# A change to a kernel

A Trainium2 kernel in raw Bass. Each change is traced through the code before it is run; then its result is given, and at the end why.

## The inputs

From the reference program:

~~~python
D_MODEL = 1024
BATCH = 1
SEQ = 128
DEPTH = 2
DEC_BATCH = 1
DEC_SEQ = 128
PAST_LEN = 128
GRID_W = 64
N_EVEN = (DEPTH + 1) // 2
N_ODD = DEPTH // 2
N_DIR = 2
HY_W = D_MODEL // 2
HY_ORDER = 2
HY_BANDS = 16
HY_EMB = 1 + 2 * HY_BANDS
HY_FF = 64
ML_W = D_MODEL // 2
ML_HEADS = 4
ML_HD = ML_W // ML_HEADS
ML_CHUNK = 64
EVEN_IN = 3 * HY_W + 4 * ML_W + N_DIR * 2 * ML_HEADS
ATT_HEADS = 16
ATT_HD = D_MODEL // ATT_HEADS
ATT_KV = 4
ATT_G = ATT_HEADS // ATT_KV
WINDOW = 128
QBLOCK = 128
ROPE_BASE = 10000.0
ODD_IN = (ATT_HEADS + 2 * ATT_KV) * ATT_HD
D_FF = 2816
N_EXPERTS = 8
TOP_K = 2
EPS = 1e-6
NEG = -1e30
kernel_name = "hyena_mlstm_swa_moe_diffusion_step"
~~~

The reference program's inputs, by name, type and shape:

~~~text
x_prompt: float32 [1, 128, 1024]
x_sample: float32 [1, 128, 1024]
state_C: float32 [1, 1, 2, 4, 128, 128]
state_n: float32 [1, 1, 2, 4, 128]
state_m: float32 [1, 1, 2, 4]
cache_k: float32 [1, 1, 4, 128, 64]
cache_v: float32 [1, 1, 4, 128, 64]
c: float32 [1, 1024]
c_ctx: float32 [1024]
norm1_g: float32 [2, 1024]
norm2_g: float32 [2, 1024]
w_ada: float32 [2, 1024, 6144]
b_ada: float32 [2, 6144]
ev_w_in: float32 [1, 1024, 3600]
ev_conv: float32 [1, 3, 1536]
hy_w1: float32 [1, 33, 64]
hy_b1: float32 [1, 64]
hy_w2: float32 [1, 64, 64]
hy_b2: float32 [1, 64]
hy_w3: float32 [1, 64, 2048]
hy_freq: float32 [1, 2, 64]
hy_d: float32 [1, 2, 512]
ml_b_gate: float32 [1, 2, 2, 4]
ml_norm_g: float32 [1, 4, 128]
ev_w_out: float32 [1, 1024, 1024]
ff_w1: float32 [1, 1024, 2816]
ff_w3: float32 [1, 1024, 2816]
ff_w2: float32 [1, 2816, 1024]
at_w_qkv: float32 [1, 1024, 1536]
at_q_g: float32 [1, 64]
at_k_g: float32 [1, 64]
at_sink: float32 [1, 16]
at_w_out: float32 [1, 1024, 1024]
moe_w_router: float32 [1, 1024, 8]
moe_b_router: float32 [1, 8]
moe_w1: float32 [1, 8, 1024, 2816]
moe_w3: float32 [1, 8, 1024, 2816]
moe_w2: float32 [1, 8, 2816, 1024]
~~~

## The kernel

This version passes the check below. Parts that the changes do not touch are left out, as marked.

~~~python
from contextlib import ExitStack
import concourse.bass as bass
import numpy as np
from concourse import mybir
# ... lines 5 to 10 stand in the diff
D = 1024
KD = D // P
G = 2
T = 128
HW = 512
# ... lines 16 to 18 left out
FF = 2816
NE = 8
QH, KV, AHD = 16, 4, 64
# ... lines 22 to 29 stand in the diff
RND = float(1.5 * 2 ** 23)
CONST_COLS = {}
def _columns():
    at = 0
# ... lines 34 to 41 left out
def constants():
    c = np.zeros((P, NCONST), np.float64)
    def put(name, a):
        at, n = CONST_COLS[name]
# ... lines 46 to 91 left out
def trunk(nc, a, o):
    with ExitStack() as ctx:
        ctx.enter_context(nc.allow_non_contiguous_dma(reason="vectors of at most 4 KB into columns"))
        def sb(name, shape, dt=F32):
            return ctx.enter_context(nc.sbuf_tensor(name, shape, dt))
# ... lines 97 to 109 stand in the diff
        modc = sb("modc", [P, 2, 6, KD, G])
        ngc = sb("ngc", [P, 4, KD])
        sca = sb("sca", [P, 4, KD, G])
# ... lines 113 to 122 left out
        hyw1 = sb("hyw1", [33, 64])
        nst = sb("nst", [P, 16])
# ... lines 125 to 130 stand in the diff
        ident = C("ident")
        def ar(at, n):
            return arena[:, at:at + n]
# ... lines 134 to 162 left out
        cv = ar(9728, 256)
        Pb = [ar(9984, 1536), ar(11520, 1536)]
# ... lines 165 to 177 stand in the diff
        slot = [sem(f"slot{i}_filled") for i in range(RING)]
        tile_used = sem("tile_used")
# ... lines 180 to 214 left out
        hT_a = sem("hT_by_act")
        hT_d = sem("hT_by_dve")
# ... lines 217 to 246 left out
        gbm = sem("gate_broadcast_made")
        gbt = sem("gate_broadcast_taken")
# ... lines 249 to 269 left out
        r_ok = sem("router_tables")
        hr_mm = sem("token_rows_turned")
# ... lines 272 to 284 stand in the diff
        w_in = a["ev_w_in"][0]
        def kmaj(w, c0, n=TW):
            return w[:, c0:c0 + n].rearrange("(k p) n -> p k n", p=P)
        base_q, base_v, base_o, base_g = 3 * HW, 3 * HW + 2 * HW, 3 * HW + 3 * HW, 3 * HW + 4 * HW
        stream = [kmaj(a["w_ada"][0], TW * i) for i in range(24)]
        stream += [kmaj(w_in, base_g, 16)]
        stream += [kmaj(w_in, base_q + TW * i) for i in range(4)]
        stream += [kmaj(w_in, base_v + TW * i) for i in range(2)]
        stream += [kmaj(w_in, base_o + TW * i) for i in range(2)]
# ... lines 294 to 326 stand in the diff
        def _(sp):
            for n, src in enumerate(stream):
# ... lines 329 to 351 stand in the diff
        @block.gpsimd
        def _(pool):
# ... lines 354 to 395 left out
        def _(eng):
            sc = nc.scalar
            n_chain = [0]
            def link(ins):
                n_chain[0] += 1
                ins.then_inc(act, 1)
                eng.wait_ge(act, n_chain[0])
# ... lines 403 to 409 left out
            def stage_row(i):
# ... lines 411 to 413 left out
                sc.copy(stage[:, i % 2, :], bank[ada_bank(i)][0:2, 0:TW]).then_inc(ada_stg, 1)
            def norm_root(i):
# ... lines 416 to 422 left out
                sc.activation(rt[:, 2 * i:2 * i + 2], ssq[:, 2 * i:2 * i + 2], ACT.Sqrt, bias=C("eps"),
                              scale=1.0 / D).then_inc(n_rt, 1)
            def take_turned(s, norm):
                for half in range(2):
                    eng.wait_ge(turned, 4 * s + half + 1)
# ... lines 428 to 430 left out
                    for j in range(4):
                        k = 4 * half + j
                        src = bank[4 + half][:, P * j:P * j + P]
# ... lines 434 to 440 left out
                    ins.then_inc(hT_a, 1)
            def gate_rows_out(s):
# ... lines 443 to 454 stand in the diff
                    n = 0 if i == 5 else 1
                    eng.wait_ge(f_arg, n + 1)
                    sc.activation(sinb[0:64, 4 + n, :], sinb[0:64, 3, :], ACT.Sin).then_inc(f_sin, 1)
# ... lines 458 to 462 left out
                if i >= 18:
                    q = i - 18
                    eng.wait_ge(f_spec, q + 1)
                    sc.copy(spec[:, q // 3, q % 3, :], bank[4 + q % 2][:, :]).then_inc(f_spt, 1)
# ... lines 467 to 469 left out
            def take_proj(j, fn):
                eng.wait_ge(tile_used, (IN0 + j if j < 15 else QKV0 + j - 15) + 1)
# ... lines 472 to 523 left out
            for d in range(NDIR):
                eng.wait_ge(cs_ok, d + 1)
                sc.copy(cout[:, d, :], bank[4 + d][:, :]).then_inc(cs_t, 1)
            sc.copy(sml[:, 240:248], bank[3][:, 288:296]).then_inc(cs_t, 1)
            eng.wait_ge(hs_q, 1)
            sc.activation(sml[:, 40:48], sml[:, 32:40], ACT.Sqrt, bias=C("eps"), scale=1.0 / HD).then_inc(hs_r, 1)
# ... lines 530 to 533 left out
            for i in range(36, 48):
                stage_row(i)
# ... lines 536 to 546 stand in the diff
            for i in range(6):
                take_proj(15 + i, cols_of(qkv, TW * i))
# ... lines 549 to 563 left out
            for v in range(KV):
# ... lines 565 to 568 left out
                for i in range(12):
                    part, h = i // 4, i % 4
                    at = 8 * v + 4 * (part > 0) + h
# ... lines 572 to 581 left out
            sc.activation(rw[:, 16:32], rw[:, 16:32], ACT.Exp).then_inc(r_e, 1)
            for q in range(4):
# ... lines 584 to 620 stand in the diff
        @block.vector
        def _(eng):
            v_ = nc.vector
            n_chain = [0]
            def link(ins):
                n_chain[0] += 1
                ins.then_inc(dve, 1)
                eng.wait_ge(dve, n_chain[0])
# ... lines 629 to 696 left out
            def gate_source(s):
                l, part = s // 2, 2 + 3 * (s % 2)
                for g in range(G):
                    ins = v_.tensor_copy(Gb[:, g, :].rearrange("p (k n) -> p k n", k=KD),
                                         bc(modc[:, l, part, :, g], P))
                ins.then_inc(gbs, 1)
# ... lines 703 to 823 left out
            for r in range(2):
                A, B, Dd = spec[:, r, 0, :], spec[:, r, 1, :], spec[:, r, 2, :]
                for g in range(G):
# ... lines 827 to 836 left out
                    v_.tensor_tensor(t_[:, 2, :], t_[:, 2, :], t_[:, 3, :], ALU.add).then_inc(fz_ok, 1)
                for g in range(G):
                    eng.wait_ge(iz_mm, 2 * r + g + 1)
                    dst = xn[:, g, 0:HW] if r else u[:, g, 0:HW]
# ... lines 841 to 843 left out
            for g in range(G):
                eng.sem_inc(rows_ok, 1)
            take_turned(1, None)
            eng.wait_ge(iz_mm, 4)
# ... lines 848 to 867 stand in the diff
                link(v_.tensor_tensor(tmpf[:, q % 2, :], bank[4 + q][:, :], Gb[:, g, c], ALU.mult))
                link(v_.tensor_tensor(x[:, g, c], x[:, g, c], tmpf[:, q % 2, :], ALU.add))
            eng.sem_inc(resid, 1)
# ... lines 871 to 875 left out
            wide = ar(3072, 1280)
# ... lines 877 to 882 left out
            for g in range(G):
# ... lines 884 to 891 left out
                if g:
                    half = qkv[:, 1, 0:1280].rearrange("p (h a b n) -> p h a b n", a=2, b=2, n=16)
# ... lines 894 to 972 left out
            place = rw[:, 88:108].rearrange("p (g e) -> p g e", g=G)
# ... lines 974 to 993 left out
            eng.sem_inc(r_sel, 1)
# ... lines 995 to 1008 left out
            eng.sem_inc(y_a, 1)
            eng.sem_inc(y_d, 1)
# ... lines 1011 to 1055 stand in the diff
        @block.tensor
# ... lines 1057 to 1063 stand in the diff
                n = i if i < 24 else ADA1 + i - 24
                landed(n)
# ... lines 1066 to 1072 left out
                ins.then_inc(tile_used, 1)
            def ada_cols(i):
                l, at = i // 24, i % 24
# ... lines 1076 to 1081 left out
            for i in range(24):
# ... lines 1083 to 1087 left out
                if i == 3:
                    eng.wait_ge(ld_h, 16 * 6)
                    mm(bank[3][0:64, 0:P], hyw1[:], C("zt", 33), True, True).then_inc(f_mm, 1)
# ... lines 1091 to 1114 left out
            def turn_rows(s):
                for q in range(4):
                    g, half = q // 2, q % 2
# ... lines 1118 to 1123 left out
            def wait_hT(s):
                eng.wait_ge(hT_a, 2 * (s + 1))
                eng.wait_ge(hT_d, 2 * (s + 1))
            def rows_of(dst, n, width=TW, k8=None):
                for g in range(G):
                    for k in range(KD):
                        w = tile(n)[:, k, :] if k8 is None else k8[:, k, :]
                        ins = mm(dst[:, width * g:width * g + width], hT[:, k, T * g:T * g + T], w, k == 0, k == KD - 1)
                return ins
            def proj(j, n, kind):
# ... lines 1134 to 1137 left out
                if kind == "cols":
                    for h in range(2):
                        for k in range(KD):
# ... lines 1141 to 1147 stand in the diff
            eng.wait_ge(f_spt, 6)
            turn_rows(0)
# ... lines 1150 to 1239 left out
            for r in range(2):
                for g in range(G):
# ... lines 1242 to 1244 left out
                    mm(bank[5 + 2 * g][:, :], C("fsn"), u[:, g, 0:HW], True, True).then_inc(fz_mm, 1)
                    fill(36 + 6 * r + g)
                for g in range(G):
                    eng.wait_ge(fz_ok, 2 * r + g + 1)
                    mm(bank[1 + 2 * g][:, :], C("ic"), hyT[g][:, 0, :], True, False)
                    mm(bank[1 + 2 * g][:, :], C("is"), hyT[g][:, 2, :], False, True).then_inc(iz_mm, 1)
# ... lines 1251 to 1261 left out
            def out_proj(n0, s, w0):
                wait_hT(s)
                for i in range(4):
# ... lines 1265 to 1267 left out
                        eng.wait_ge(ro_t, n - 1)
                    rows_of(bank[n % 2], w0 + i).then_inc(tile_used, 1)
# ... lines 1270 to 1318 stand in the diff
                proj(15 + i, QKV0 + i, "rows")
            for q in range(4):
# ... lines 1321 to 1329 left out
            for q in range(3):
                for v in range(KV):
                    src = (kd[:, q, v] if q < 2 else ckd[:, v]).rearrange("p d n -> p (d n)")
# ... lines 1333 to 1379 left out
            rows_of(bank[0], None, NE, msm[:, 0:64].rearrange("p (k n) -> p k n", k=KD)).then_inc(r_mm, 1)
# ... lines 1381 to 1390 left out
            mm(bank[1][:, 8:16], ones[:, :], sel[:, 0, :], False, True)
            mm(bank[1][:, 16:24], ones[:, :], sel[:, 0, :], True, False)
# ... lines 1393 to 1463 stand in the diff
        "at_k_g", "at_sink", "at_w_out", "moe_w_router", "moe_b_router", "moe_w1", "moe_w3", "moe_w2"]
_OUTS = [("y_prompt", (1, T, D)), ("y_sample", (1, T, D)), ("C", (1, 1, NDIR, NH, HD, HD)), ("n", (1, 1, NDIR, NH, HD)),
         ("m", (1, 1, NDIR, NH)), ("k", (1, 1, KV, T, AHD)), ("v", (1, 1, KV, T, AHD))]
def kernel(**inputs):
# ... lines 1468 to 1470 left out
    arrays, ins, outs = {}, {}, {}
# ... lines 1472 to 1474 left out
        ins[name] = nc.dram_tensor(f"in_{name}", arr.shape, mybir.dt.from_np(arr.dtype), kind="ExternalInput").ap()
    for name, shape in _OUTS:
        outs[name] = nc.dram_tensor(f"out_{name}", shape, F32, kind="ExternalOutput").ap()
# ... lines 1478 to 1480 left out
~~~

## The check

Each version is built for the chip and then run in the instruction-level simulator with its race detector on. The run must end, and the outputs must be finite and agree with the reference within bounds. A version can fail by a data race, a semaphore race, a deadlock, NaN or inf, wrong values, a read of memory that it has not written, or a refusal by the build. The simulator fills memory that was never written with NaN and refuses most reads of bytes that still belong to an earlier tile.

## Change 1, to the kernel above

~~~diff
--- before.py
+++ after.py
@@ -5,6 +5,7 @@
 ALU = mybir.AluOpType
 ACT = mybir.ActivationFunctionType
 F32 = mybir.dt.float32
+F32R = mybir.dt.float32r
 I32 = mybir.dt.int32
 AX = mybir.AxisListType.X
 P = 128
@@ -22,8 +23,12 @@
 ROWS = 40
 TW = 256
 RING = 11
-NFT = FF // P
+RAW = 4
+SPL = 3
 NCH = FF // TW
+NFW = 3 * NCH
+HALFK = KD // 2
+XB = 4
 EPS = 1e-6
 NEG = -1e30
 TWO_PI = 2.0 * np.pi
@@ -97,13 +102,12 @@
         def sem(name):
             return ctx.enter_context(nc.semaphore(name))
         bank = [ctx.enter_context(nc.psum_tensor(f"bank{i}", [P, 512], F32)) for i in range(8)]
-        ring = sb("ring", [P, RING, 2048])
+        raw = sb("raw", [P, RAW, 2048])
         cst = sb("cst", [P, NCONST])
         x = sb("x", [P, G, D])
         hT = sb("hT", [P, KD, G * T])
         xn = sb("xn", [P, G, D])
         Gb = sb("Gb", [P, G, D])
-        arena = sb("arena", [P, 16896])
         stage = sb("stage", [2, 2, TW])
         condT = sb("condT", [P, KD, G])
         modb = sb("modb", [P, 2, 48])
@@ -125,6 +129,19 @@
         msm = sb("msm", [P, 96])
         mlx = sb("mlx", [ROWS, 2])
         flag = sb("flag", [1, 1], I32)
+        SPARE = (RING - RAW - 2 * SPL) * 2048
+        with nc.sbuf_tensor("raw_more", [P, RING - RAW, 2048], F32) as raw_more, \
+                nc.sbuf_tensor("arena", [P, 16896], F32) as arena:
+            pass
+        w_hi = sb("w_hi", [P, SPL, 2048], F32R)
+        w_lo = sb("w_lo", [P, SPL, 2048], F32R)
+        sb("spare", [P, SPARE])
+        x_hi = sb("x_hi", [P, KD, G * T], F32R)
+        x_lo = sb("x_lo", [P, KD, G * T], F32R)
+        sb("arena_low", [P, 12800 - 4096])
+        g_hi = sb("g_hi", [P, 2, TW], F32R)
+        g_lo = sb("g_lo", [P, 2, TW], F32R)
+        sb("arena_high", [P, 16896 - 12800 - 4 * TW])
         def C(name, rows=P):
             at, n = CONST_COLS[name]
             return cst[0:rows, at:at + n]
@@ -165,13 +182,12 @@
         PTb = [ar(13056, 1536), ar(14592, 1536)]
         qkg = ar(16128, 128)
         sinkb = ar(16256, 16)
-        xg = [ar(2048 * i, 2048).rearrange("p (k n) -> p k n", k=KD) for i in range(2)]
-        Psel = [ar(4096 + 512 * i, 512).rearrange("p (g n) -> p g n", g=G) for i in range(2)]
-        PselT = [ar(5120 + 512 * i, 512).rearrange("p (s n) -> p s n", s=2) for i in range(2)]
-        ys = ar(6144, 2048).rearrange("p (s n) -> p s n", s=2)
+        Psel = [ar(4096 + 256 * i, 256).rearrange("p (g n) -> p g n", g=G) for i in range(2)]
+        PselT = [ar(5120 + 256 * i, 256) for i in range(2)]
+        ys = ar(6144, 1024)
         acc = ar(8192, 2048).rearrange("p (g n) -> p g n", g=G)
         sa = [ar(10240 + 256 * i, 256) for i in range(2)]
-        gT = [ar(10752 + 256 * i, 256) for i in range(2)]
+        grow = [ar(10752 + 256 * i, 256) for i in range(2)]
         tmpf = ar(11264, 1024).rearrange("p (i n) -> p i n", i=2)
         rw = ar(12288, 512)
         tmpr = ar(14848, 1024).rearrange("p (i n) -> p i n", i=2)
@@ -272,13 +288,19 @@
         hr_t = sem("token_rows_taken")
         p_ok = sem("selector_built")
         gj = sem("gather_ready")
-        gj_t = sem("gather_taken")
+        gj_t = sem("selector_turned_taken")
+        x_h = sem("input_high_parts")
+        x_l = sem("input_low_parts")
         cb = sem("combine_ready")
         cb_t = sem("combine_taken")
-        h_mm = sem("even_hidden_ready")
+        hi_ok = sem("weight_high_parts")
+        lo_ok = sem("weight_low_parts")
+        split_used = sem("split_tile_used")
         h_sa = sem("hidden_silu")
         h_g = sem("hidden_gated")
-        h_w2 = sem("even_hidden_used")
+        h_t = sem("hidden_turned")
+        gh_ok = sem("hidden_high_parts")
+        gl_ok = sem("hidden_low_parts")
         y_a = sem("ffn_taken_by_act")
         y_d = sem("ffn_taken_by_dve")
         fin = sem("output_rows")
@@ -294,33 +316,55 @@
         stream += [kmaj(w_in, TW * i) for i in range(6)]
         stream += [kmaj(a["w_ada"][1], TW * i) for i in range(24)]
         stream += [kmaj(a["ev_w_out"][0], TW * i) for i in range(4)]
-        for c in range(NCH):
-            stream += [kmaj(a["ff_w1"][0], TW * c), kmaj(a["ff_w3"][0], TW * c),
-                       a["ff_w2"][0][TW * c:TW * c + TW, :].rearrange("(j p) n -> p j n", p=P)]
-        stream += [kmaj(a["at_w_qkv"][0], TW * i) for i in range(6)]
-        stream += [kmaj(a["at_w_out"][0], TW * i) for i in range(4)]
-        NPRE = len(stream)
-        assert NPRE % RING == 0 and (3 * NCH) % RING == 0
-        IN0, ADA1, WOUT, FF0 = 24, 39, 63, 67
-        QKV0, AOUT = FF0 + 3 * NCH, FF0 + 3 * NCH + 6
+        NA = len(stream)
+        late = [kmaj(a["at_w_qkv"][0], TW * i) for i in range(6)]
+        late += [kmaj(a["at_w_out"][0], TW * i) for i in range(4)]
+        IN0, ADA1, WOUT = 24, 39, 63
+        QKV0, AOUT = NA, NA + 6
+        GATHERS = NE + 1
+        MOE0 = NFW + len(late)
+        assert XB * NFW % RAW == 0 and XB * NFW % SPL == 0 and NFW % SPL == 0 and NE % XB == 0
+        def place_of(n):
+            if n < NA:
+                s, more = n % RING, 16 * (n // RING + 1)
+            else:
+                s, more = late_at(n - NA + NFW)
+            return (raw[:, s, :] if s < RAW else raw_more[:, s - RAW, :]), slot[s], more
+        def late_at(j):
+            s = j % RAW
+            return s, 16 * len(range(s, NA, RING)) + 32 * (j // RAW + 1)
         def tile(n, k=KD):
-            return ring[:, n % RING, :].rearrange("p (k n) -> p k n", k=k)
+            return place_of(n)[0].rearrange("p (k n) -> p k n", k=k)
         def ada_bank(i):
             return i % 2 if i < 24 else 0
-        FFN0 = (0, FF0, 0, FF0 % RING)
-        def expert_counts(p, par):
-            return (p * (2 * NCH) + NCH * (1 + par), p * (6 * NCH) + (NPRE + 3 * NCH * par),
-                    p * (2 * NFT) + NFT * (1 + par), 0)
-        def wait_hidden(eng, f, t):
-            if t % 2 == 0:
-                eng.wait_ge(h_mm, f[0] + (t // 2 + 1))
-            else:
-                eng.wait_ge(tile_used, f[1] + (3 * (t // 2) + 2))
-        def wait_down(eng, f, t):
-            if t % 2 == 0:
-                eng.wait_ge(h_w2, f[0] + (t // 2 + 1))
-            else:
-                eng.wait_ge(tile_used, f[1] + (3 * (t // 2) + 3))
+        FFN0 = (G, None, 0, 0, 0)
+        def expert(p, i, r):
+            e = r * NE + i
+            return (1, p, G * NCH + NCH * e, NFW * (1 + e), MOE0 + NFW * e)
+        def plus(p, step, n):
+            return n if p is None else p * step + n
+        def n_unit(f, c, g=0):
+            return plus(f[1], XB * NCH, f[2] + f[0] * c + g + 1)
+        def n_split(f, i):
+            return plus(f[1], XB * NFW, f[3] + i + 1)
+        def at_a(c):
+            return 3 * c - (c > 0)
+        def at_b(c):
+            return 3 * c + (c == 0)
+        def at_w(c):
+            return min(3 * c + 4, NFW - 1)
+        def order():
+            for c in range(NCH):
+                yield "A", c
+                yield "B", c
+                if c:
+                    yield "W", c - 1
+            yield "W", NCH - 1
+        for n_, (kind_, c_) in enumerate(order()):
+            assert n_ == {"A": at_a, "B": at_b, "W": at_w}[kind_](c_)
+        def unit_at(f, c, g):
+            b = g if f[0] == G else c % 2
+            return b, bank[b], bank[2 + g] if f[0] == G else bank[6 + b]
         STATE_STORES = 16 * (NDIR + 2)
         block = ctx.enter_context(nc.Block())
         @block.sync
@@ -329,23 +373,57 @@
                 if n >= RING:
                     sp.wait_ge(tile_used, n - RING + 1)
                 k, w = src.shape[1], src.shape[2]
-                sp.dma_start(ring[:, n % RING, 0:k * w].rearrange("p (k n) -> p k n", k=k), src
-                             ).then_inc(slot[n % RING], 16)
-            w1 = a["moe_w1"][0].rearrange("e (k p) n -> e p k n", p=P)
-            w3 = a["moe_w3"][0].rearrange("e (k p) n -> e p k n", p=P)
-            w2 = a["moe_w2"][0].rearrange("e (j p) n -> e p j n", p=P)
-            with sp.Fori(0, NE) as e:
-                for c in range(NCH):
-                    for i, w in enumerate((w1, w3, w2)):
-                        n = 3 * c + i
-                        sp.wait_ge(tile_used, e * (3 * NCH) + (NPRE + n - RING + 1))
-                        if i < 2:
-                            src = w[bass.ds(e, 1), :, :, TW * c:TW * c + TW]
-                            dst = tile(n)
-                        else:
-                            src = w[bass.ds(e, 1), :, 2 * c:2 * c + 2, :]
-                            dst = tile(n, 2)
-                        sp.dma_start(dst, src.rearrange("a p k n -> p (a k) n")).then_inc(slot[n % RING], 16)
+                dst, filled, _ = place_of(n)
+                sp.dma_start(dst[:, 0:k * w].rearrange("p (k n) -> p k n", k=k), src).then_inc(filled, 16)
+            def load(j, kind, c, w1, w3, w2):
+                s = j % RAW
+                cols_, rows_ = slice(TW * c, TW * c + TW), slice(HALFK * (kind == "B"), HALFK * (kind == "B") + HALFK)
+                if kind == "W":
+                    for i in range(2):
+                        sp.dma_start(raw[:, s, D * i:D * i + D], w2(2 * c + i)).then_inc(slot[s], 16)
+                else:
+                    t = raw[:, s, :].rearrange("p (k n) -> p k n", k=HALFK)
+                    sp.dma_start(t[:, :, 0:TW], w1(rows_, cols_)).then_inc(slot[s], 16)
+                    sp.dma_start(t[:, :, TW:2 * TW], w3(rows_, cols_)).then_inc(slot[s], 16)
+            w1 = a["ff_w1"][0].rearrange("(k p) n -> p k n", p=P)
+            w3 = a["ff_w3"][0].rearrange("(k p) n -> p k n", p=P)
+            w2 = a["ff_w2"][0].rearrange("(j p) n -> p j n", p=P)
+            for j, (kind, c) in enumerate(order()):
+                if j < RAW:
+                    sp.wait_ge(tile_used, range(j, NA, RING)[-1] + 1)
+                else:
+                    sp.wait_ge(lo_ok, j - RAW + 1)
+                load(j, kind, c, lambda r, n: w1[:, r, n], lambda r, n: w3[:, r, n], lambda i: w2[:, i, :])
+            for i, src in enumerate(late):
+                j = NFW + i
+                if i < RAW:
+                    sp.wait_ge(lo_ok, j - RAW + 1)
+                else:
+                    sp.wait_ge(tile_used, QKV0 + i - RAW + 1)
+                for h in range(2):
+                    t = raw[:, j % RAW, D * h:D * h + D].rearrange("p (k n) -> p k n", k=HALFK)
+                    sp.dma_start(t, src[:, HALFK * h:HALFK * h + HALFK, :]).then_inc(slot[j % RAW], 16)
+            e1 = a["moe_w1"][0].rearrange("e (k p) n -> e p k n", p=P)
+            e3 = a["moe_w3"][0].rearrange("e (k p) n -> e p k n", p=P)
+            e2 = a["moe_w2"][0].rearrange("e (j p) n -> e p j n", p=P)
+            def experts(r):
+                with sp.Fori(0, NE // XB) as p:
+                    for i in range(XB):
+                        f = expert(p, i, r)
+                        e = bass.ds(p * XB + i, 1)
+                        for n, (kind, c) in enumerate(order()):
+                            if r == 0 and i == 0 and n < RAW:
+                                sp.wait_ge(tile_used, QKV0 + len(late) - RAW + n + 1)
+                            sp.wait_ge(lo_ok, n_split(f, n - RAW))
+                            load(f[4] + n, kind, c,
+                                 lambda rr, nn: e1[e, :, rr, nn].rearrange("a p k n -> p (a k) n"),
+                                 lambda rr, nn: e3[e, :, rr, nn].rearrange("a p k n -> p (a k) n"),
+                                 lambda jj: e2[e, :, jj, :].rearrange("a p n -> p (a n)"))
+            experts(0)
+            sp.wait_ge(r_ok, 1)
+            crowded = sp.value_load(flag[0:1, 0:1], min_val=0, max_val=1)
+            with sp.If(crowded > 0):
+                experts(1)
             sp.wait_ge(stored_st, STATE_STORES)
             sp.wait_ge(stored_kv, 32)
             sp.wait_ge(stored, 32)
@@ -443,12 +521,34 @@
                 for q in range(4):
                     eng.wait_ge(gbm, 4 * s + q + 1)
                     sc.copy(Gb[:, q // 2, 512 * (q % 2):512 * (q % 2) + 512], bank[4 + q][:, :]).then_inc(gbt, 1)
-            def ffn_silu(f, t, NS):
-                S = NS * P
-                wait_hidden(eng, f, t)
-                if f is not FFN0 or t >= 2:
-                    eng.wait_ge(h_g, f[2] + (t - 1))
-                sc.activation(sa[t % 2][:, 0:S], bank[t % 2][:, 0:S], ACT.Silu).then_inc(h_sa, 1)
+            def high(f, i):
+                s, count = late_at(f[4] + i)
+                eng.wait_ge(slot[s], plus(f[1], XB * NFW // RAW * 32, count))
+                if f is FFN0 and i < SPL:
+                    eng.wait_ge(tile_used, NA)
+                else:
+                    eng.wait_ge(split_used, n_split(f, i - SPL))
+                sc.copy(w_hi[:, (f[3] + i) % SPL, :], raw[:, s, :]).then_inc(hi_ok, 1)
+            def silu(f, c):
+                eng.wait_ge(split_used, n_split(f, at_b(c)))
+                for g in range(f[0]):
+                    b, up, _ = unit_at(f, c, g)
+                    if f is not FFN0 or c > 0:
+                        eng.wait_ge(h_g, n_unit(f, c - (1 if f is FFN0 else 2), g))
+                    sc.activation(sa[b], up[:, 0:TW], ACT.Silu).then_inc(h_sa, 1)
+            def hidden_high(f, c):
+                for g in range(f[0]):
+                    b, _, turn = unit_at(f, c, g)
+                    eng.wait_ge(h_t, n_unit(f, c, g))
+                    sc.copy(g_hi[:, b, :], turn[:, 0:TW]).then_inc(gh_ok, 1)
+            def chunk(f, c):
+                if c:
+                    hidden_high(f, c - 1)
+                high(f, at_a(c + 1) if c < NCH - 1 else at_w(c))
+                silu(f, c)
+                if c < NCH - 1:
+                    high(f, at_b(c + 1))
+                    high(f, at_w(c))
             for i in range(24):
                 stage_row(i)
                 if i in (5, 9):
@@ -536,11 +636,18 @@
             take_turned(1, None)
             gate_rows_out(0)
             norm_root(1)
+            high(FFN0, 0)
             take_turned(2, 2)
-            for t in range(NFT):
-                ffn_silu(FFN0, t, 2)
-                if t == 1:
+            high(FFN0, 1)
+            eng.wait_ge(hT_a, 6)
+            eng.wait_ge(hT_d, 6)
+            for g in range(G):
+                sc.copy(x_hi[:, :, T * g:T * g + T], hT[:, :, T * g:T * g + T]).then_inc(x_h, 1)
+            for c in range(NCH):
+                chunk(FFN0, c)
+                if c == 0:
                     gate_rows_out(1)
+            hidden_high(FFN0, NCH - 1)
             eng.wait_ge(stored_st, STATE_STORES)
             norm_root(2)
             take_turned(3, 1)
@@ -584,37 +691,36 @@
                 eng.wait_ge(hr_mm, q + 1)
                 sc.copy(xn[:, q // 2, 512 * (q % 2):512 * (q % 2) + 512], bank[4 + q][:, :]).then_inc(hr_t, 1)
             gate_rows_out(3)
-            def experts(NS):
-                S = NS * P
-                NJ = 2 * NS + 1
-                def gather(par, reg, base):
-                    kb = 512 // S
-                    for q in range(2 * NS):
-                        eng.wait_ge(gj, reg + (base + q + 1))
-                        sc.copy(xg[par][:, kb * q:kb * q + kb, 0:S],
-                                bank[2 + q % 2][:, :].rearrange("p (k n) -> p k n", k=kb)).then_inc(gj_t, 1)
-                    eng.wait_ge(gj, reg + (base + NJ))
-                    sc.copy(PselT[par][:, 0:NS, :],
-                            bank[2][:, 0:256 * NS].rearrange("p (s n) -> p s n", s=NS)).then_inc(gj_t, 1)
-                gather(0, 0, 0)
-                with eng.Fori(0, NE // 2) as p:
-                    for par in range(2):
-                        f = expert_counts(p, par)
-                        for t in range(NFT):
-                            ffn_silu(f, t, NS)
-                            if t == 12:
-                                gather(1 - par, p * (2 * NJ), NJ * (1 + par))
-                        wait_down(eng, f, NFT - 1)
-                        eng.wait_ge(cb, p * 8 + 4 * (1 + par))
-                        for s in range(NS):
-                            ins = sc.copy(ys[:, s, 0:512], bank[4 + 2 * s][:, :])
-                        ins.then_inc(y_a, 1)
+            def gather(n0, par, p=None, step=0):
+                for q in range(2):
+                    eng.wait_ge(gj, plus(p, 3 * step, 3 * n0 + q + 1))
+                    sc.copy(x_hi[:, 4 * q:4 * q + 4, T * par:T * par + T],
+                            bank[2 + q][:, :].rearrange("p (k n) -> p k n", k=4)).then_inc(x_h, 1)
+                eng.wait_ge(gj, plus(p, 3 * step, 3 * n0 + 3))
+                sc.copy(PselT[par], bank[7][:, 0:G * T]).then_inc(gj_t, 1)
+            def experts(r):
+                gather(GATHERS * r, 0)
+                with eng.Fori(0, NE // XB) as p:
+                    for i in range(XB):
+                        f = expert(p, i, r)
+                        if i == 0:
+                            high(f, 0)
+                            high(f, 1)
+                        for c in range(NCH):
+                            chunk(f, c)
+                        if i < XB - 1:
+                            high(f, NFW)
+                        gather(GATHERS * r + i + 1, 1 - i % 2, p, XB)
+                        hidden_high(f, NCH - 1)
+                        if i < XB - 1:
+                            high(f, NFW + 1)
+                        eng.wait_ge(split_used, n_split(f, NFW - 1))
+                        sc.copy(ys[:, 0:512], bank[4][:, :]).then_inc(y_a, 1)
             eng.wait_ge(r_ok, 1)
+            experts(0)
             crowded = eng.value_load(flag[0:1, 0:1], min_val=0, max_val=1)
-            with eng.If(crowded < 1):
+            with eng.If(crowded > 0):
                 experts(1)
-            with eng.Else():
-                experts(2)
             eng.wait_ge(fin, 1)
             for g, name in enumerate(("y_prompt", "y_sample")):
                 eng.dma_start(o[name][0], x[:, g, :]).then_inc(stored, 16)
@@ -848,20 +954,44 @@
             gate_source(0)
             add_projection(0, 0)
             mod_columns(1)
-            def ffn_gate(f, t, NS):
-                S = NS * P
-                eng.wait_ge(h_sa, f[2] + (t + 1))
-                if f is not FFN0 or t >= 2:
-                    wait_down(eng, f, t - 2)
-                v_.tensor_tensor(gT[t % 2][:, 0:S], sa[t % 2][:, 0:S], bank[t % 2][:, S:2 * S], ALU.mult
-                                 ).then_inc(h_g, 1)
+            def low(f, i):
+                s, _ = late_at(f[4] + i)
+                n = (f[3] + i) % SPL
+                eng.wait_ge(hi_ok, n_split(f, i))
+                v_.tensor_tensor(w_lo[:, n, :], raw[:, s, :], w_hi[:, n, :].bitcast(F32), ALU.subtract
+                                 ).then_inc(lo_ok, 1)
+            def gated(f, c):
+                for g in range(f[0]):
+                    b, up, _ = unit_at(f, c, g)
+                    eng.wait_ge(h_sa, n_unit(f, c, g))
+                    v_.tensor_tensor(grow[b], sa[b], up[:, TW:2 * TW], ALU.mult).then_inc(h_g, 1)
+            def hidden_low(f, c):
+                for g in range(f[0]):
+                    b, _, turn = unit_at(f, c, g)
+                    eng.wait_ge(gh_ok, n_unit(f, c, g))
+                    v_.tensor_tensor(g_lo[:, b, :], turn[:, 0:TW], g_hi[:, b, :].bitcast(F32), ALU.subtract
+                                     ).then_inc(gl_ok, 1)
+            def chunk(f, c):
+                if c:
+                    hidden_low(f, c - 1)
+                low(f, at_a(c + 1) if c < NCH - 1 else at_w(c))
+                gated(f, c)
+                if c < NCH - 1:
+                    low(f, at_b(c + 1))
+                    low(f, at_w(c))
             norm_rows(1)
+            low(FFN0, 0)
             take_turned(2, 2)
-            for t in range(NFT):
-                ffn_gate(FFN0, t, 2)
-                if t == 0:
-                    gate_source(1)
-            wait_down(eng, FFN0, NFT - 1)
+            for g in range(G):
+                eng.wait_ge(x_h, g + 1)
+                v_.tensor_tensor(x_lo[:, :, T * g:T * g + T], hT[:, :, T * g:T * g + T],
+                                 x_hi[:, :, T * g:T * g + T].bitcast(F32), ALU.subtract).then_inc(x_l, 1)
+            low(FFN0, 1)
+            gate_source(1)
+            for c in range(NCH):
+                chunk(FFN0, c)
+            hidden_low(FFN0, NCH - 1)
+            eng.wait_ge(split_used, NFW)
             eng.wait_ge(gbt, 8)
             for q in range(4):
                 g, c = q // 2, slice(512 * (q % 2), 512 * (q % 2) + 512)
@@ -1011,45 +1141,59 @@
             eng.sem_inc(r_ok, 1)
             eng.wait_ge(hr_t, 4)
             gate_source(3)
-            def experts(NS):
-                S = NS * P
-                def selector(par, e):
-                    for g in range(G):
-                        ins = v_.tensor_scalar(Psel[par][:, g, 0:S], C("iota")[:, 0:S],
-                                               place[:, g, bass.ds(e + 1, 1)], None, ALU.is_equal)
-                    ins.then_inc(p_ok, 1)
-                selector(0, 0)
-                with eng.Fori(0, NE // 2) as p:
-                    for par in range(2):
-                        eng.wait_ge(gj, p * (4 * NS + 2) + (2 * NS + 1) * (par + 1))
-                        selector(1 - par, p * 2 + (par + 1))
-                        f = expert_counts(p, par)
-                        for t in range(NFT):
-                            ffn_gate(f, t, NS)
-                            if t == 2:
-                                for q in range(4):
-                                    g, c = q // 2, slice(512 * (q % 2), 512 * (q % 2) + 512)
-                                    eng.wait_ge(cb, p * 8 + (4 * par + q + 1))
-                                    v_.scalar_tensor_tensor(
-                                        acc[:, g, c], bank[2 + q % 2][:, :], gates[:, g, bass.ds(p * 2 + par, 1)],
-                                        acc[:, g, c], ALU.mult, ALU.add).then_inc(cb_t, 1)
-                        wait_down(eng, f, NFT - 1)
-                        eng.wait_ge(cb, p * 8 + 4 * (1 + par))
-                        for s in range(NS):
-                            ins = v_.tensor_copy(ys[:, s, 512:1024], bank[5 + 2 * s][:, :])
-                        ins.then_inc(y_d, 1)
+            def selector(par, r, e):
+                for g in range(G):
+                    ins = v_.tensor_scalar(Psel[par][:, g, :], C("iota")[:, P * r:P * r + P],
+                                           place[:, g, bass.ds(e + 1, 1)], None, ALU.is_equal)
+                ins.then_inc(p_ok, 1)
+            def gather(n0, par, p=None, step=0):
+                for q in range(2):
+                    eng.wait_ge(x_h, plus(p, 2 * step, G + 2 * n0 + q + 1))
+                    dst = slice(4 * q, 4 * q + 4), slice(T * par, T * par + T)
+                    v_.tensor_tensor(x_lo[:, dst[0], dst[1]], bank[2 + q][:, :].rearrange("p (k n) -> p k n", k=4),
+                                     x_hi[:, dst[0], dst[1]].bitcast(F32), ALU.subtract).then_inc(x_l, 1)
+            def combined(n0, p, step, e, h):
+                for q in (2 * h, 2 * h + 1):
+                    c = slice(512 * (q % 2), 512 * (q % 2) + 512)
+                    eng.wait_ge(cb, plus(p, 4 * step, 4 * n0 + q + 1))
+                    v_.scalar_tensor_tensor(acc[:, h, c], bank[2 + q % 2][:, :], gates[:, h, bass.ds(e, 1)],
+                                            acc[:, h, c], ALU.mult, ALU.add).then_inc(cb_t, 1)
+            def experts(r):
+                if r:
+                    eng.wait_ge(gj, 3 * GATHERS * r)
+                selector(0, r, 0)
+                gather(GATHERS * r, 0)
+                with eng.Fori(0, NE // XB) as p:
+                    for i in range(XB):
+                        f = expert(p, i, r)
+                        if i == 0:
+                            low(f, 0)
+                            low(f, 1)
+                        for c in range(NCH):
+                            chunk(f, c)
+                            if c in (1, 3):
+                                combined(GATHERS * r + i, p, XB, p * XB + i, c // 2)
+                            if c == 6:
+                                eng.wait_ge(gj, p * (3 * XB) + 3 * (GATHERS * r + i + 1))
+                                selector(1 - i % 2, r, p * XB + (i + 1))
+                        if i < XB - 1:
+                            low(f, NFW)
+                        gather(GATHERS * r + i + 1, 1 - i % 2, p, XB)
+                        hidden_low(f, NCH - 1)
+                        if i < XB - 1:
+                            low(f, NFW + 1)
+                        eng.wait_ge(split_used, n_split(f, NFW - 1))
+                        v_.tensor_copy(ys[:, 512:1024], bank[5][:, :]).then_inc(y_d, 1)
+                for h in range(G):
+                    combined(GATHERS * r + NE, None, 0, NE, h)
+            experts(0)
             crowded = eng.value_load(flag[0:1, 0:1], min_val=0, max_val=1)
-            with eng.If(crowded < 1):
+            with eng.If(crowded > 0):
                 experts(1)
-            with eng.Else():
-                experts(2)
             eng.wait_ge(gbt, 16)
+            eng.wait_ge(cb_t, 4 * GATHERS)
             for q in range(4):
                 g, c = q // 2, slice(512 * (q % 2), 512 * (q % 2) + 512)
-                eng.wait_ge(cb, 4 * NE + q + 1)
-                link(v_.scalar_tensor_tensor(acc[:, g, c], bank[2 + q % 2][:, :], gates[:, g, NE:NE + 1],
-                                             acc[:, g, c], ALU.mult, ALU.add))
-                eng.sem_inc(cb_t, 1)
                 link(v_.tensor_tensor(acc[:, g, c], acc[:, g, c], Gb[:, g, c], ALU.mult))
                 link(v_.tensor_tensor(x[:, g, c], x[:, g, c], acc[:, g, c], ALU.add))
             eng.sem_inc(fin, 1)
@@ -1057,7 +1201,8 @@
         def _(eng):
             pe = nc.tensor
             def landed(n):
-                eng.wait_ge(slot[n % RING], 16 * (n // RING + 1))
+                _, filled, count = place_of(n)
+                eng.wait_ge(filled, count)
             def mm(out, lhsT, rhs, start, stop):
                 return pe.matmul(out, lhsT, rhs, start=start, stop=stop)
             def ada_main(i):
@@ -1141,7 +1286,7 @@
                             ins = mm(b[:, TW * h:TW * h + TW], tile(n)[:, k, P * h:P * h + P], hT[:, k, :],
                                      k == 0, k == KD - 1)
                 elif kind == "gates":
-                    ins = rows_of(b, n, 16, ring[:, n % RING, 0:128].rearrange("p (k n) -> p k n", k=KD))
+                    ins = rows_of(b, n, 16, place_of(n)[0][:, 0:128].rearrange("p (k n) -> p k n", k=KD))
                 else:
                     ins = rows_of(b, n)
                 ins.then_inc(tile_used, 1)
@@ -1270,49 +1415,64 @@
             wait_hT(1)
             gate_rows(0)
             out_proj(0, 1, WOUT)
-            def hidden(f, t, NS, rhs, land):
-                S = NS * P
-                c, j = t // 2, t % 2
-                if j == 0:
-                    land(3 * c)
-                    land(3 * c + 1)
-                if f is not FFN0 or t >= 2:
-                    eng.wait_ge(h_g, f[2] + (t - 1))
-                for i in range(2):
-                    w = tile(3 * c + i + f[3])
-                    for k in range(KD):
-                        ins = mm(bank[t % 2][:, S * i:S * i + S], w[:, k, P * j:P * j + P], rhs[:, k, 0:S],
-                                 k == 0, k == KD - 1)
-                    if j == 1:
-                        ins.then_inc(tile_used, 1)
-                if j == 0:
-                    ins.then_inc(h_mm, 1)
-            def down(f, t, NS, land):
-                c, j = t // 2, t % 2
-                if j == 0:
-                    land(3 * c + 2)
-                eng.wait_ge(h_g, f[2] + (t + 1))
-                w = tile(3 * c + 2 + f[3], 2)
-                for s in range(NS):
-                    for half in range(2):
-                        ins = mm(bank[4 + 2 * s + half][:, :], gT[t % 2][:, P * s:P * s + P],
-                                 w[:, j, 512 * half:512 * half + 512], t == 0, t == NFT - 1)
-                ins.then_inc(tile_used if j == 1 else h_w2, 1)
+            def wide(f, c, i):
+                n = at_b(c) if i else at_a(c)
+                w = (f[3] + n) % SPL
+                hi, lo = (t[:, w, :].rearrange("p (k n) -> p k n", k=HALFK) for t in (w_hi, w_lo))
+                eng.wait_ge(lo_ok, n_split(f, n))
+                for g in range(f[0]):
+                    b, up, _ = unit_at(f, c, g)
+                    at = g if f is FFN0 else f[2] // NCH % 2
+                    if i == 0 and (f is not FFN0 or c > 0):
+                        eng.wait_ge(h_g, n_unit(f, c - (1 if f is FFN0 else 2), g))
+                    for kk in range(HALFK):
+                        k = HALFK * i + kk
+                        xh, xl = (t[:, k, T * at:T * at + T] for t in (x_hi, x_lo))
+                        mm(up[:, :], xh, hi[:, kk, :], k == 0, False)
+                        mm(up[:, :], xh, lo[:, kk, :], False, False)
+                        ins = mm(up[:, :], xl, hi[:, kk, :], False, k == KD - 1)
+                ins.then_inc(split_used, 1)
+            def turn_hidden(f, c):
+                for g in range(f[0]):
+                    b, _, turn = unit_at(f, c, g)
+                    eng.wait_ge(h_g, n_unit(f, c, g))
+                    for j in range(2):
+                        ins = pe.transpose(turn[:, P * j:P * j + P], grow[b][:, P * j:P * j + P], ident)
+                    ins.then_inc(h_t, 1)
+            def down(f, c):
+                n = at_w(c)
+                w = (f[3] + n) % SPL
+                hi, lo = (t[:, w, :].rearrange("p (j n) -> p j n", j=2) for t in (w_hi, w_lo))
+                eng.wait_ge(lo_ok, n_split(f, n))
+                for g in range(f[0]):
+                    b, _, _ = unit_at(f, c, g)
+                    eng.wait_ge(gl_ok, n_unit(f, c, g))
+                    for j in range(2):
+                        gh, gl = (t[:, b, P * j:P * j + P] for t in (g_hi, g_lo))
+                        first, last = c == 0 and j == 0, c == NCH - 1 and j == 1
+                        outs = [(bank[4 + 2 * g + h][:, :], slice(512 * h, 512 * h + 512)) for h in range(2)]
+                        for out, cc in outs:
+                            mm(out, gh, hi[:, j, cc], first, False)
+                            mm(out, gh, lo[:, j, cc], False, False)
+                        for out, cc in outs:
+                            ins = mm(out, gl, hi[:, j, cc], False, last)
+                ins.then_inc(split_used, 1)
             turn_rows(2)
             wait_hT(2)
             eng.wait_ge(ro_t, 4)
-            def land_ff(i):
-                landed(FF0 + i)
-            for t in range(NFT):
-                hidden(FFN0, t, 2, hT, land_ff)
-                if t == 1:
+            eng.wait_ge(x_l, 2)
+            for c in range(NCH):
+                wide(FFN0, c, 0)
+                if c:
+                    turn_hidden(FFN0, c - 1)
+                wide(FFN0, c, 1)
+                if c == 0:
                     gate_rows(1)
                     eng.wait_ge(gbt, 8)
-                if t >= 2:
-                    if t == 2:
-                        down(FFN0, 0, 2, land_ff)
-                    down(FFN0, t - 1, 2, land_ff)
-            down(FFN0, NFT - 1, 2, land_ff)
+                if c:
+                    down(FFN0, c - 1)
+            turn_hidden(FFN0, NCH - 1)
+            down(FFN0, NCH - 1)
             turn_rows(3)
             wait_hT(3)
             for i in range(6):
@@ -1393,71 +1553,61 @@
             mm(bank[1][:, 16:24], ones[:, :], sel[:, 1, :], False, True).then_inc(r_pos, 1)
             eng.wait_ge(hr_t, 4)
             gate_rows(3)
-            def experts(NS):
-                S = NS * P
-                NJ = 2 * NS + 1
-                def gather(par, reg_p, base_p, reg_g, base_g, reg_c, base_c):
-                    eng.wait_ge(p_ok, reg_p + base_p)
-                    kb = 512 // S
-                    for q in range(NJ):
-                        if q >= 2:
-                            eng.wait_ge(gj_t, reg_g + (base_g + q - 1))
-                        elif base_c:
-                            eng.wait_ge(cb_t, reg_c + base_c)
-                        if q < NJ - 1:
-                            for kk in range(kb):
-                                k = kb * q + kk
-                                for g in range(G):
-                                    ins = mm(bank[2 + q % 2][:, S * kk:S * kk + S], xn[:, g, P * k:P * k + P],
-                                             Psel[par][:, g, 0:S], g == 0, g == 1)
-                        else:
-                            for s in range(NS):
-                                for g in range(G):
-                                    ins = pe.transpose(bank[2][:, 256 * s + P * g:256 * s + P * g + P],
-                                                       Psel[par][:, g, P * s:P * s + P], ident)
-                        ins.then_inc(gj, 1)
-                def combine(par, reg_g, base_g, reg_c, base_c, reg_y, base_y):
-                    eng.wait_ge(gj_t, reg_g + base_g)
-                    eng.wait_ge(y_a, reg_y + base_y)
-                    eng.wait_ge(y_d, reg_y + base_y)
-                    for q in range(4):
-                        g, half = q // 2, q % 2
-                        if q >= 2:
-                            eng.wait_ge(cb_t, reg_c + (base_c + q - 1))
-                        for s in range(NS):
-                            ins = mm(bank[2 + half][:, :], PselT[par][:, s, P * g:P * g + P],
-                                     ys[:, s, 512 * half:512 * half + 512], s == 0, s == NS - 1)
-                        ins.then_inc(cb, 1)
-                eng.wait_ge(hr_t, 4)
-                gather(0, 0, 1, 0, 0, 0, 0)
-                eng.wait_ge(gbt, 16)
-                with eng.Fori(0, NE // 2) as p:
-                    rg, rc, rp = p * (2 * NJ), p * 8, p * 2
-                    for par in range(2):
-                        f = expert_counts(p, par)
-                        def land(i):
-                            n = 3 * NCH * par + i
-                            eng.wait_ge(slot[n % RING], p * (2 * 16 * 3) + 16 * (NPRE // RING + n // RING + 1))
-                        eng.wait_ge(gj_t, rg + NJ * (1 + par))
-                        for t in range(NFT):
-                            hidden(f, t, NS, xg[par], land)
-                            if t == 2:
-                                combine(1 - par, rg, NJ * (1 + par), rc, 4 * par, rp, par + 1)
-                            if t == 1:
-                                eng.wait_ge(y_a, rp + (par + 1))
-                                eng.wait_ge(y_d, rp + (par + 1))
-                            if t >= 1:
-                                down(f, t - 1, NS, land)
-                            if t == 12:
-                                gather(1 - par, rp, 2 + par, rg, NJ * (1 + par), rc, 4 * (1 + par))
-                        down(f, NFT - 1, NS, land)
-                combine(1, 0, NJ * (NE + 1), 0, 4 * NE, 0, NE + 1)
+            def gather(n0, par, p=None, step=0):
+                eng.wait_ge(p_ok, plus(p, step, n0 + 1))
+                if n0:
+                    eng.wait_ge(cb_t, plus(p, 4 * step, 4 * n0))
+                for q in range(2):
+                    for kk in range(4):
+                        k = 4 * q + kk
+                        for g in range(G):
+                            ins = mm(bank[2 + q][:, P * kk:P * kk + P], xn[:, g, P * k:P * k + P],
+                                     Psel[par][:, g, :], g == 0, g == 1)
+                    ins.then_inc(gj, 1)
+                for g in range(G):
+                    ins = pe.transpose(bank[7][:, T * g:T * g + T], Psel[par][:, g, :], ident)
+                ins.then_inc(gj, 1)
+            def combine(n0, p, step, r, par, h):
+                if h == 0:
+                    eng.wait_ge(gj_t, plus(p, step, (n0 + 1)))
+                    eng.wait_ge(x_l, plus(p, 2 * step, G + 2 * (n0 + 1)))
+                    eng.wait_ge(y_a, plus(p, step, n0 - r + 1))
+                    eng.wait_ge(y_d, plus(p, step, n0 - r + 1))
+                else:
+                    eng.wait_ge(cb_t, plus(p, 4 * step, 4 * n0 + 2))
+                for i in range(2):
+                    mm(bank[2 + i][:, :], PselT[par][:, T * h:T * h + T], ys[:, 512 * i:512 * i + 512], True, True
+                       ).then_inc(cb, 1)
+            def experts(r):
+                gather(GATHERS * r, 0)
+                with eng.Fori(0, NE // XB) as p:
+                    for i in range(XB):
+                        f = expert(p, i, r)
+                        n0 = GATHERS * r + i
+                        eng.wait_ge(x_l, p * (2 * XB) + (G + 2 * (n0 + 1)))
+                        for c in range(NCH):
+                            wide(f, c, 0)
+                            if c:
+                                turn_hidden(f, c - 1)
+                            wide(f, c, 1)
+                            if c == 1:
+                                eng.wait_ge(y_a, p * XB + (n0 - r + 1))
+                                eng.wait_ge(y_d, p * XB + (n0 - r + 1))
+                            if c:
+                                down(f, c - 1)
+                            if c in (1, 3):
+                                combine(n0, p, XB, r, 1 - i % 2, c // 2)
+                        gather(n0 + 1, 1 - i % 2, p, XB)
+                        turn_hidden(f, NCH - 1)
+                        down(f, NCH - 1)
+                for h in range(G):
+                    combine(GATHERS * r + NE, None, 0, r, 1, h)
+            eng.wait_ge(gbt, 16)
             eng.wait_ge(r_ok, 1)
+            experts(0)
             crowded = eng.value_load(flag[0:1, 0:1], min_val=0, max_val=1)
-            with eng.If(crowded < 1):
+            with eng.If(crowded > 0):
                 experts(1)
-            with eng.Else():
-                experts(2)
 _INS = ["x_prompt", "x_sample", "state_C", "state_n", "state_m", "cache_k", "cache_v", "c", "c_ctx",
         "norm1_g", "norm2_g", "w_ada", "b_ada", "ev_w_in", "ev_conv", "hy_w1", "hy_b1", "hy_w2", "hy_b2", "hy_w3",
         "hy_freq", "hy_d", "ml_b_gate", "ml_norm_g", "ev_w_out", "ff_w1", "ff_w3", "ff_w2", "at_w_qkv", "at_q_g",
~~~

### Trace

1. The diff, hunk by hunk.
 - Constants: adds `F32R`, `RAW`=4, `SPL`=3, `NFW`=33, `HALFK`=4, `XB`=4 and drops `NFT`.
 - SBUF: `ring` becomes `raw` (4 slots) plus a temporary `raw_more` (7); `raw_more` and `arena` are opened and closed, then overlaid by `w_hi`, `w_lo`, `spare`, `x_hi`, `x_lo`, `g_hi`, `g_lo`.
 - Arena views: `Psel`, `PselT` and `ys` shrink; `grow` replaces `gT`.
 - Semaphores: adds `x_h`, `x_l`, `hi_ok`, `lo_ok`, `split_used`, `h_t`, `gh_ok`, `gl_ok`.
 - Helpers: new index functions (`place_of`, `late_at`, `expert`, `n_unit`, `n_split`, `at_a/b/w`).
 - SP: half-tile loads, two DMAs per slot.
 - ACT: high parts, silu, turned hidden, gather, experts.
 - DVE: low parts, gating, combine.
 - PE: three-product matmuls with hidden rows turned back; banks 0-7.

2. Does the overlay land where meant? The `raw_more` block holds 7*2048 columns; `w_hi`+`w_lo`+`spare` hold 3+3+1 times 2048. In `arena`, `x_hi` is 0-2047, `x_lo` 2048-4095, `arena_low` 8704 columns to 12800, `g_hi` 12800-13311, `g_lo` 13312-13823, `arena_high` 3072 to 16896. Both sums match, so the total does not grow. The handles are used after their `with` closes; whether the builder objects is not printed, but addresses coincide if release is last-in first-out.

3. View clashes: `Psel` 4096-4607, `PselT` 5120-5631, `ys` 6144-7167, `acc` 8192-10239, `sa` 10240-10751, `grow` 10752-11263, `rw` 12288-12799. None meets `x_hi`, `x_lo` or `g_*`. `PTb` and `qkv` belong to attention, between the two feed-forwards.

4. Ring indices. `NA`=67, matching `WOUT`=63 plus four. Slot 0 has tiles 0,11,...,66, seven loads, 112. FFN load j=0 waits `tile_used` 67, then adds 32; `high(FFN0,0)` waits 7*16+32=144. For j=4, SP waits `lo_ok` 1, low part 0 done. Late tile i=0 is j=33, slot 1, waiting `lo_ok` 30. Expert 0 starts at j=43, slot 3; previous user j=39 is late tile 6, and `tile_used, QKV0 + 10 - 4 + 0 + 1`=74 is exactly its use. For p=1 the loop adds 132 splits and 33*32=1056 slot counts; 132 divides by 4 and by 3. The indices hold.

5. Can two DMAs on one slot semaphore satisfy a wait early? The waits are for both, 32 at a time, and the next pair is issued only after `lo_ok` or `tile_used` shows the slot consumed. The Trainium skill's DMA page warns against two in-flight DMAs sharing a count when a wait asks for only one; here only the sum is awaited.

6. Order check: A0,B0,A1,B1,W0,A2,... `at_a(1)`=2, `at_b(1)`=3, `at_w(0)`=4, `at_a(10)`=29, `at_b(10)`=30, `at_w(9)`=31, `at_w(10)`=32. The build assert covers all of them.

7. Deadlock in FFN0? ACT runs high 0 and 1, x_hi, then chunk 0: high(2), silu(0) on `split_used` 2, high(3) on 1, high(4) on 2. PE's `wide(0,0)` and `wide(0,1)` need `lo_ok` 1 and 2, given before DVE's chunk 0. `gate_rows(1)` needs `gate_source(1)`, also earlier on DVE. Chunk 1: `hidden_high(0)` waits `h_t` 2; PE needs `lo_ok` 3 from DVE's `low(2)`, already made. high(7) waits `split_used` 5, from `down(0)`, which needs `hidden_low(0)`, first in DVE's chunk 1. Chunk 10: high(32) waits 30, from A10. No cycle appears.

8. FFN0 banks. Up uses 0 and 1, turned 2 and 3, down 4-7. `wide(c,0)` waits `h_g` of c-1; `turn_hidden(c)` follows `down(c-1)`, which waited `gl_ok`; `down(0)` follows `gbt` 8. ACT and DVE read one bank in turn through `h_sa` and `gh_ok`.

9. Expert buffers: NCH=11 is odd, so chunk 10 and the next expert's chunk 0 both use bank 0, `sa[0]` and `grow[0]`. The wait `n_unit(f, -2)` is f[2]-1, which does not cover the last unit. Is that a race? PE has already run `turn_hidden(f, NCH - 1)`, waiting `h_g` for that unit, before the next `wide`. ACT's silu waits B0's `split_used`, later on PE, and DVE's gating waits silu. The skill's TensorE page has matmuls complete in program order, so the transposes have read `grow[0]`. This hole is closed indirectly.

10. Gather and combine counts. Nine gathers per pass. Gather n0+1 waits `cb_t` 4*(n0+1), and each expert combines four times; the final one makes 36, matching `4 * GATHERS`. Combine waits `gj_t`, `x_l` and `y_a`; expert 0 needs `y_a` 1, supplied by `eng.sem_inc(y_a, 1)`. Gather's bank 7 follows `down(9)` with its `gl_ok`; the next `turn_hidden(1)` in bank 7 comes after combine's `gj_t` wait at c=1. `down(0)` waits `y_a`/`y_d` before overwriting banks 4 and 5. `x_hi` parity is (2+e)%2, agreeing with `1 - i % 2`.

11. The expert-end order: ACT does high(33) on split 30, gather, `hidden_high(10)`, high(34) on split 31, then `ys` after split 32. PE issues gather before `turn_hidden(10)`. Its `p_ok` comes from DVE's c=6, its `cb_t` from c=3. This advances; the last expert of each half skips the early splits and takes them at i=0.

12. First combine reads `PselT[1]` and `ys` before any expert wrote them, weighted by `gates` column 0. Their initial bytes come from lines 995-1008, left out. The names are still `PselT` and `ys`, now plain 2-D views; a whole-view fill would fit both shapes.

13. Operand legality: matmul operands are both F32R within each product, transposes stay F32, low parts read one PSUM tensor at most and write F32R to SBUF. `start` is on the first product of each group, and concurrent groups hold separate banks. The high-plus-low products keep precision near fp32.

14. ACT writes `x_hi` over arena 0-2047 before `eng.wait_ge(stored_st, STATE_STORES)`; previously nothing in FFN0 wrote the low arena. If `cout` lay there, the stores would race. Its location is left out, and nothing printed places it there.

15. In a crowded run the final `link` reads `acc` after a `cb_t` wait for 36, not 72, on the same engine, but also after PE's wait for `cb_t` 70 ahead of `cb` 71 and after the earlier `link` waits. That needs the flag set, which the inputs may not do.

16. Weighing: all printed waits and counts agree. The riskiest new access is `w_hi` over the old ring slots, closed by `eng.wait_ge(tile_used, NA)`. Remaining doubts are the early `x_hi` write against state stores, and closed handles. The forecast is a pass, with a data race as the likeliest alternative.

Verdict before the run: it passes the check (chance of passing: 66 in 100).

### Result

The version passed the check.

## Why change 1 passed

A near version failed with a data race:

~~~text
PsumBankConflict: PSUM bank conflict (core 0): PE WRITE(bank7) and the earlier Activation READ(bank7) both use PSUM bank 7, partitions 0-31, and nothing orders them: the earlier instruction is Activation instruction #328 and engine PE is only synchronized with Activation instructions through #324.
Prior Instruction I-3727 : ACT TensorCopy wait:S[gate_broadcast_made]>=16 out=[dt.float32@Gb_set+1536:[[2048, 128], [1, 512]]] in=[dt.float32@bank7_set:[[512, 128], [1, 512]]]  update:S[gate_broadcast_taken]++1
[cut]
~~~

From that version to this one:

~~~diff
--- before.py
+++ after.py
@@ -1603,4 +1603,5 @@
                 for h in range(G):
                     combine(GATHERS * r + NE, None, 0, r, 1, h)
+            eng.wait_ge(gbt, 16)
             eng.wait_ge(r_ok, 1)
             experts(0)
~~~

The easiest place to break is PE's first gather. `gate_rows(3)` fills `bank[4 + q]`, and ACT copies those banks into `Gb`, counting `gbt` up to 16. The old gather used only banks 2 and 3, so the old `eng.wait_ge(gbt, 16)` could stand after it, before `down` wrote banks 4 to 7. The new gather turns the selector into `bank[7][:, T * g:T * g + T]`, and with n0 = 0 it skips its `cb_t` wait. What holds PE back from bank 7 is therefore `eng.wait_ge(gbt, 16)` ahead of `experts(0)`.

The near version differs by that one line. Its message names a PE write of bank 7 against ACT's copy of bank 7, which waited `gate_broadcast_made` 16 and adds to `gate_broadcast_taken`: the last copy of `gate_rows_out(3)`. PE was synchronized with ACT only through #324, and the copy is #328. `gate_rows_out(3)` makes four copies, likely #325 to #328, so #324 is likely the last copy counted by `eng.wait_ge(hr_t, 4)`. The deciding rule is in the message and the PSUM page: two engines may not be in one bank and quadrant unordered. On hardware, by that page, two such accesses at the same time raise PSUM_COLLISION, and the colliding read mostly returns wrong data.

The trace in hindsight. The forecast was right, but no step reached the line that decides it. Step 10 is false in one sentence: "Gather's bank 7 follows `down(9)`" holds only inside the loop; the first gather of pass 0 follows `gate_rows(3)`, and only `gbt` 16 protects it. Step 16's "all printed waits and counts agree" is false against step 15: after a crowded run `cb_t` ends at 72 and the wait asks 36. The passing version has that line; that path is not shown to have run. Steps 12 and 14 rested on left-out lines, step 2 on the builder; the pass settles step 2's doubt about the builder for the build, and the other two for the simulator only.

To carry over. When a change moves a step into another PSUM bank, find that bank's last reader on another engine before the step's first use, ahead of any loop, and check that the wait on that reader comes first.
